# A change to a kernel

A Trainium2 kernel in Tile for eight cores. Each change is traced through the code before it is run; then its result is given, and at the end why.

## The inputs

From the reference program:

~~~python
D_MODEL = 2048
BATCH = 1
SEQ = 256
DEPTH = 1
GRID_W = 64
CTX_LEN = 256
CONV_WIDTH = D_MODEL // 2
CONV_TAPS = 3
N_DIFF_HEADS = 8
DIFF_HEAD_DIM = 64
ATTN_WIDTH = N_DIFF_HEADS * 2 * DIFF_HEAD_DIM
ROPE_THETA = 10000.0
AXIS_ROT = DIFF_HEAD_DIM // 2
Q_BLOCK = 128
RMS_EPS = 1e-6
QK_SCALE = DIFF_HEAD_DIM ** -0.5
A_OFF = 0
Q_OFF = A_OFF + 4 * CONV_WIDTH
K_OFF = Q_OFF + ATTN_WIDTH
V_OFF = K_OFF + ATTN_WIDTH
ZB_OFF = V_OFF + ATTN_WIDTH
G_OFF = ZB_OFF + ATTN_WIDTH
PROJ_COLS = G_OFF + 2 * D_MODEL
kernel_name = "hybrid_shortconv_diffattn_dit_block"
_drawn_inputs = setup_float32
def setup_float32(seed: int = 0) -> dict:
    key = jax.random.key(0)
    ks = jax.random.split(key, 14)
    f32 = jnp.float32
    x = jax.random.normal(ks[0], (BATCH, SEQ, D_MODEL), f32)
    c = jax.random.normal(ks[1], (BATCH, D_MODEL), f32)
    ctx = jax.random.normal(ks[2], (BATCH, CTX_LEN, D_MODEL), f32)
    c_ctx = jax.random.normal(ks[3], (D_MODEL,), f32)
    w_ada = jax.random.normal(ks[4], (DEPTH, D_MODEL, 3 * D_MODEL), f32) * (0.5 * D_MODEL ** -0.5)
    b_ada = jax.random.normal(ks[5], (DEPTH, 3 * D_MODEL), f32) * 0.01
    w_in = jax.random.normal(ks[6], (DEPTH, D_MODEL, PROJ_COLS), f32) * (D_MODEL ** -0.5)
    conv_w = jax.random.normal(ks[7], (DEPTH, CONV_TAPS, CONV_WIDTH), f32) * (CONV_TAPS ** -0.5)
    diff_lambda = jax.random.normal(ks[8], (DEPTH, 4, DIFF_HEAD_DIM), f32) * 0.1
    subln_w = 1.0 + 0.01 * jax.random.normal(ks[9], (DEPTH, 2 * DIFF_HEAD_DIM), f32)
    w_out_a = jax.random.normal(ks[10], (DEPTH, CONV_WIDTH, D_MODEL), f32) * (CONV_WIDTH ** -0.5)
    w_out_b = jax.random.normal(ks[11], (DEPTH, ATTN_WIDTH, D_MODEL), f32) * (ATTN_WIDTH ** -0.5)
    w_o = jax.random.normal(ks[12], (DEPTH, D_MODEL, D_MODEL), f32) * (D_MODEL ** -0.5)
    final_norm_w = 1.0 + 0.01 * jax.random.normal(ks[13], (D_MODEL,), f32)
    return {"x": x, "c": c, "ctx": ctx, "c_ctx": c_ctx, "w_ada": w_ada, "b_ada": b_ada,
            "w_in": w_in, "conv_w": conv_w, "diff_lambda": diff_lambda, "subln_w": subln_w,
            "w_out_a": w_out_a, "w_out_b": w_out_b, "w_o": w_o, "final_norm_w": final_norm_w}
def setup_float32(seed=0):
    import zlib
    import numpy as np
    out = dict(_drawn_inputs(seed))
    spreads = {}
    factors = {'b_ada': 7.352, 'diff_lambda': 8.0, 'subln_w': 8.0, 'final_norm_w': 5.563}
    for name, (base, spread) in spreads.items():
        noise = np.random.default_rng([zlib.crc32(name.encode()), seed]).standard_normal(out[name].shape)
        drawn = base * np.exp(spread * noise) if base else spread * noise
        out[name] = __import__('jax').numpy.asarray(drawn.astype(out[name].dtype))
    for name, factor in factors.items():
        out[name] = (out[name] * factor).astype(out[name].dtype)
    return out
def setup_inputs():
    return {k: jnp.asarray(v).astype(jnp.bfloat16) for k, v in setup_float32(0).items()}
~~~

## The kernel

This version passes the check below.

~~~python
import math
import numpy as np
import concourse.bass as bass
from concourse import mybir
from concourse.kernels.custom_comms.operand import DstId, remote_transfer
from concourse.libnrt import PhysicalAddress, get_dma_mask_from_physical, logical_to_physical_core_id
P = 128
D = 2048
KT = 16
T = 256
CW = 1024
Q_OFF = 4096
K_OFF = 5120
V_OFF = 6144
ZB_OFF = 7168
G_OFF = 8192
EPS = 1e-6
LAM_INIT = 0.8 - 0.6 * math.exp(0.0)
QK = 64 ** -0.5
LAG = 4
WARM = (10, 4, 1, 10, 8)
COLS = ("core_a", "core_b", "hbm")
def input_shard_spec():
    return {
        "x": (None, None, COLS),
        "ctx": (None, None, COLS),
        "conv_w": (None, None, COLS),
        "w_out_a": (None, None, COLS),
        "w_out_b": (None, None, COLS),
        "w_o": (None, None, COLS),
        "final_norm_w": (COLS,),
    }
def _tables():
    rows = T // 64
    row = np.repeat(np.arange(rows, dtype=np.float32), 64)
    col = np.tile(np.arange(64, dtype=np.float32), rows)
    inv = (10000.0 ** (-np.arange(0, 32, 2, dtype=np.float32) / 32)).astype(np.float32)
    ar, ac = row[:, None] * inv, col[:, None] * inv
    ang = np.concatenate([ar, ar, ac, ac], axis=-1)
    cos, sin = np.cos(ang).T, np.sin(ang).T
    cos = np.concatenate([cos, cos], 0)
    sin = np.concatenate([sin, sin], 0)
    rot = np.zeros((P, P), np.float32)
    for m in range(P):
        base, j = m // 32 * 32, m % 32
        if j < 16:
            rot[base + j + 16, m] = -1.0
        else:
            rot[base + j - 16, m] = 1.0
    return np.concatenate([cos, sin, rot], 1).astype(mybir.dt.np(mybir.dt.bfloat16))
def _peers(arm):
    node = arm.node_id_4 & 1
    base = arm.logical - arm.logical % 8
    return [logical_to_physical_core_id(base + r, node) for r in range(8)], arm.logical % 8
def _engines(src, dst, n, taken=0):
    free = get_dma_mask_from_physical(src, dst) & ~taken
    mine = [e for e in range(15, -1, -1) if free >> e & 1][:n]
    assert len(mine) == n
    return sum(1 << e for e in mine)
def kernel(tc, ins, outs):
    nc = tc.nc
    bf, f32, i32 = mybir.dt.bfloat16, mybir.dt.float32, mybir.dt.int32
    A = mybir.AluOpType
    F = mybir.ActivationFunctionType
    E = mybir.EngineType
    X = mybir.AxisListType.X
    out = outs[0]
    w_in, w_ada, w_o = ins["w_in"][0], ins["w_ada"][0], ins["w_o"][0]
    w_oa, w_ob = ins["w_out_a"][0], ins["w_out_b"][0]
    V, S, G, SY, TE = nc.vector, nc.scalar, nc.gpsimd, nc.sync, nc.tensor
    table = nc.inline_tensor(_tables(), name="rope_tab")
    eye = nc.inline_tensor(np.concatenate([np.eye(P), np.ones((P, P))], 1).astype(mybir.dt.np(mybir.dt.bfloat16)), name="eye_tab")
    with (
        tc.sbuf_pool(name="sb", bufs=1) as sb,
        tc.psum_pool(name="pmm", bufs=3) as pmm,
        tc.psum_pool(name="pst", bufs=3) as pst,
        tc.psum_pool(name="ptr", bufs=2) as ptr,
    ):
        def tl(name, shape, dt=bf, tag=None):
            return sb.tile(shape, dt, name=name, tag=tag or name)
        def mm_tile():
            return pmm.tile([P, 512], f32, name="mm")
        def tr_tile():
            return ptr.tile([P, 1024], bf, name="tr")
        def after(i, *deps):
            for d in deps:
                tc.add_manual_dep(i.ins, d.ins.name, mybir.DependencyInfo(mybir.DependencyClass.Sync, mybir.DependencyReason.DATA),
                                  reason="order of exchanges")
        def rsqrt16(m, name):
            a = tl(name + "_a", [P, 1], f32)
            y = tl(name + "_y", [P, 1], f32)
            V.tensor_scalar(y[:].bitcast(i32), m.bitcast(i32), -0.5, float(0x5F3759DF), A.mult, A.add)
            V.scalar_tensor_tensor(a[:], y[:], m, y[:], A.mult, A.mult)
            V.tensor_scalar(y[:], a[:], -3.0, y[:], A.add, A.mult)
            V.scalar_tensor_tensor(a[:], y[:], m, y[:], A.mult, A.mult)
            V.tensor_scalar(y[:], a[:], -12.0, y[:], A.add, A.mult)
            return y
        bulk = []
        def load(dst, src):
            i = SY.dma_start(out=dst, in_=src)
            if len(bulk) >= LAG:
                after(i, bulk[-LAG])
            bulk.append(i)
            return i
        xc = tl("xc", [P, 2, 2, 256])
        cin = tl("cin", [P, 2, KT])
        tab = tl("tab", [P, 640])
        idt = tl("idt", [P, 256])
        ident, onesq = idt[:, 0:128], idt[:, 128:256]
        cosT, sinT, rot = tab[:, 0:256], tab[:, 256:512], tab[:, 512:640]
        ones = onesq[0:1, :]
        S.dma_start(out=xc[:, 0], in_=ins["x"][0].rearrange("(t p) c -> p t c", p=P))
        S.dma_start(out=xc[:, 1], in_=ins["ctx"][0].rearrange("(t p) c -> p t c", p=P))
        G.dma_start(out=cin[:, 0], in_=ins["c"][0].rearrange("(p k) -> p k", p=P))
        G.dma_start(out=cin[:, 1], in_=ins["c_ctx"][:].rearrange("(p k) -> p k", p=P))
        G.dma_start(out=idt[:], in_=eye[:, :])
        row = tl("row", [1, 256 + 128 + 256 + 768])
        dl_r, sub_r, fw_r, b_r = row[:, 0:256], row[:, 256:384], row[:, 384:640], row[:, 640:1408]
        cw = tl("cw", [3, P])
        pid = SY.partition_id()
        wada = tl("wada", [P, 3, KT, 256])
        wav = w_ada.rearrange("(p k) c -> p k c", p=P)
        def load_ada(s):
            off = (2048, 0, 4096)[s]
            for q in range(4):
                r = load(wada[:, s, 4 * q:4 * q + 4], wav[:, 4 * q:4 * q + 4, bass.ds(pid * 256 + off, 256)])
                if s == 1 and q == 0:
                    hold.append(r)
        hold = []
        load_ada(0)
        SY.dma_start(out=b_r.rearrange("o (s c) -> o s c", s=3),
                     in_=ins["b_ada"][:].rearrange("o (s c) -> o s c", s=3)[:, :, bass.ds(pid * 256, 256)])
        load_ada(1)
        wiv = w_in.rearrange("(k p) c -> p k c", p=P)
        par, pair = pid & 1, pid >> 1
        sec_off = [(Q_OFF, ZB_OFF), (K_OFF, V_OFF), (0, 1024), (2048, 3072)]
        wsec = []
        for i, (e, o) in enumerate(sec_off):
            w = tl(f"w_s{i}", [P, KT, 256])
            for q in range(4):
                if i < 2:
                    ks = slice(q % 2 * 8 + q // 2, q % 2 * 8 + 8, 2)
                else:
                    ks = slice(4 * q, 4 * q + 4)
                r = load(w[:, ks], wiv[:, ks, bass.ds(pair * 256 + par * (o - e) + e, 256)])
                if (i, q) == (0, 3):
                    hold.append(r)
                if (i, q) == (1, 3):
                    hold.append(r)
            wsec.append(w)
            if i == 1:
                SY.dma_start(out=tab[:], in_=table[:, :])
                SY.dma_start(out=dl_r, in_=ins["diff_lambda"].rearrange("l a b -> l (a b)"))
                SY.dma_start(out=sub_r, in_=ins["subln_w"][:, :])
                SY.dma_start(out=fw_r, in_=ins["final_norm_w"][:].unsqueeze(0))
                SY.dma_start(out=cw[:], in_=ins["conv_w"][0])
        wg = tl("wg", [P, 2, KT, 256])
        for s in range(2):
            for q in range(4):
                load(wg[:, s, 4 * q:4 * q + 4], wiv[:, 4 * q:4 * q + 4, bass.ds(pid * 256 + G_OFF + s * D, 256)])
        load_ada(2)
        wo = tl("wo", [P, KT, 256])
        for q in range(4):
            load(wo[:, 4 * q:4 * q + 4], w_o.rearrange("(k p) c -> p k c", p=P)[:, 4 * q:4 * q + 4])
        wout = tl("wout", [P, 2, 8, 256])
        for s, w in ((0, w_oa), (1, w_ob)):
            for q in range(2):
                load(wout[:, s, 4 * q:4 * q + 4], w.rearrange("(k p) c -> p k c", p=P)[:, 4 * q:4 * q + 4])
        xres = xc[:, 0]
        ss_m = tl("ss_m", [P, 4], f32)
        ss_e = tl("ss_e", [P, 8, 4], f32)
        h_m = [[tl(f"h_m{w}{i}", [P, 256]) for i in range(2)] for w in range(2)]
        h_e = [[tl(f"h_e{w}{i}", [P, 8, 256]) for i in range(2)] for w in range(2)]
        e1 = tl("e1", [P, 2, 768])
        e2 = tl("e2", [P, 2, 512])
        d1 = tl("d1", [P, 2, 768])
        d2 = tl("d2", [P, 2, 512])
        ua_m = tl("ua_m", [P, T])
        ua_e = tl("ua_e", [P, 8, T])
        ub_m = [tl(f"ub_m{i}", [P, P]) for i in range(2)]
        ub_e = [tl(f"ub_e{i}", [P, 8, P]) for i in range(2)]
        m_m = [tl(f"m_m{i}", [P, 2, P]) for i in range(2)]
        m_e = [tl(f"m_e{i}", [P, 8, 2 * P]) for i in range(2)]
        z_m = [tl(f"z_m{i}", [P, 256]) for i in range(2)]
        z_e = [tl(f"z_e{i}", [P, 8, 256]) for i in range(2)]
        s_m = [tl(f"s_m{i}", [P, 1], f32) for i in range(2)]
        s_e = [tl(f"s_e{i}", [P, 8, 1], f32) for i in range(2)]
        shared = [ss_e, *h_e[0], *h_e[1], d1, d2, ua_e, *ub_e, *m_e, *z_e, *s_e]
        wz = tl("wz", [P, 384])
        V.memset(wz[:], 0.0)
        tiny = tl("tiny", [P, 9], f32)
        V.memset(tiny[:], EPS / 8)
        eps8 = tiny[:, 0:8]
        S.activation(tiny[:, 8:9], tiny[:, 8:9], F.Tanh)
        for t in z_e:
            V.memset(t[:], 0.0)
        with (
            tc.collective(replica_groups=[list(range(8))], shared_outs=[t[:] for t in shared], sems=16) as cc,
            tc.manual_schedule(engines={E.PE, E.DVE, E.Activation, E.Pool}),
        ):
            sems = iter(cc.sems)
            def gather(dst, src):
                s = next(sems)
                inc = cc.remote_dma_broadcast_einops(dst, src, remote_sem=s, repeat="R p f -> S p R f")
                cc.wait_inc(s, inc, acquire=[dst])
            def pair_swap(dst, src):
                s = next(sems)
                for arm in tc.SwitchCoreId([E.Pool], n=256):
                    phys, me = _peers(arm)
                    taken, transfers = 0, []
                    for t in range(2):
                        to = phys[me - me % 2 + t]
                        mask = _engines(arm.pa.phys, to, 8, taken)
                        taken |= mask
                        pa = PhysicalAddress.from_phys(to)
                        transfers.append(remote_transfer(dst_ids=[DstId(rid=arm.pa.rid, pnc=pa.pnc)], dma_engine_mask=mask,
                                                         remote_sem=s.sem, src=src[:, t], dst=dst[:, me % 2]))
                    cc.remote_dma_fused(transfers)
                cc.wait_inc(s, 16, acquire=[dst[:]])
            def to_rank0(dst, src):
                s = next(sems)
                for arm in tc.SwitchCoreId([E.Pool], n=256):
                    phys, me = _peers(arm)
                    mask = _engines(arm.pa.phys, phys[0], 8)
                    cc.remote_dma(dst[:, me], src[:], remote_sem=s, pid=PhysicalAddress.from_phys(phys[0]).pnc,
                                  routing_id=arm.pa.rid, dma_engine_mask=mask)
                    if me == 0:
                        cc.wait_inc(s, 64, acquire=[dst[:]])
            def warm(n):
                p = mm_tile()
                for i in range(n):
                    TE.matmul(p[:, 0:256], wz[:, 0:128], wz[:, 128:384], start=True, stop=True)
            for w in range(2):
                for t in range(2):
                    sq = tl(f"sq{w}{t}", [P, 256])
                    o = ss_m[:, 2 * w + t:2 * w + t + 1]
                    if t:
                        sums = [S.activation(sq[:], xc[:, w, t], F.Square, accum_out=o)]
                    else:
                        sums_v = V.scalar_tensor_tensor(sq[:], xc[:, w, t], 1.0, xc[:, w, t], A.mult, A.mult, accum_out=o)
            after(hold[0], sums[0], sums_v)
            gather(ss_e[:], ss_m[:])
            th = tl("th_c", [P, 2, KT], f32)
            S.activation(th[:], cin[:], F.Tanh, scale=0.5)
            sc_f = tl("sc_f", [P, 2, KT], f32)
            V.scalar_tensor_tensor(sc_f[:], th[:], 1.0, cin[:], A.add, A.mult)
            sc = tl("sc", [P, KT, 2])
            V.tensor_scalar(sc[:].rearrange("p k c -> p c k"), sc_f[:], 0.5, None, A.mult)
            pa = mm_tile()
            mod_m = tl("mod_m", [P, 8], f32)
            def ada_cols(s):
                def o(t):
                    return pa[:, (s * 2 + t) * 2:(s * 2 + t) * 2 + 2]
                TE.matmul(pa[:, s * 4:s * 4 + 4], wz[:, 0:128], wz[:, 128:132], start=True, stop=False)
                for k in range(KT):
                    for t in range(2):
                        TE.matmul(o(t), wada[:, s, k, t * 128:t * 128 + 128], sc[:, k, :], start=False, stop=False)
                    if k == 7:
                        for t in range(2):
                            TE.matmul(o(t), b_r[:, (1 - s) * 256 + t * 128:(1 - s) * 256 + t * 128 + 128], ones[:, 0:2], start=False, stop=False)
                TE.matmul(pa[:, s * 4:s * 4 + 4], wz[:, 0:128], wz[:, 128:132], start=False, stop=True)
            warm(WARM[0])
            ada_cols(0)
            warm(WARM[1])
            ms = tl("ms", [P, 4], f32)
            V.tensor_reduce(ms[:], ss_e[:].rearrange("p r c -> p c r"), X, A.add)
            V.tensor_scalar(ms[:], ms[:], 1.0 / D, EPS, A.mult, A.add)
            ry = tl("ry", [P, 4], f32)
            ra = tl("ra", [P, 4], f32)
            V.tensor_scalar(ry[:].bitcast(i32), ms[:].bitcast(i32), -0.5, float(0x5F3759DF), A.mult, A.add)
            for c in (-3.0, -12.0):
                V.tensor_tensor(ra[:], ry[:], ry[:], A.mult)
                V.tensor_tensor(ra[:], ra[:], ms[:], A.mult)
                V.scalar_tensor_tensor(ry[:], ra[:], c, ry[:], A.add, A.mult)
            xn = tl("xn", [P, 2, 2, 256])
            for w in range(2):
                for t in range(2):
                    V.tensor_scalar(xn[:, w, t], xc[:, w, t], ry[:, 2 * w + t:2 * w + t + 1], 1.0 / 16, A.mult, A.mult)
            V.tensor_scalar(mod_m[:, 0:4], pa[:, 0:4], 1.0, None, A.add)
            xT = []
            for w in range(2):
                pt = tr_tile()
                for i in range(2):
                    for t in range(2):
                        TE.transpose(pt[:, (i * 2 + t) * 128:(i * 2 + t + 1) * 128], xn[:, w, t, i * 128:(i + 1) * 128], ident)
                xT.append(pt)
            warm(WARM[2])
            ada_cols(1)
            mod_ready = V.tensor_copy(mod_m[:, 4:8], pa[:, 4:8])
            def modulate(w, i, eng):
                o, src = h_m[w][i][:], xT[w][:, i * 256:(i + 1) * 256]
                a, b = mod_m[:, i * 2 + w:i * 2 + w + 1], mod_m[:, 4 + i * 2 + w:4 + i * 2 + w + 1]
                if eng is S:
                    return S.activation(o, src, F.Identity, scale=a, bias=b)
                return V.tensor_scalar(o, src, a, b, A.mult, A.add)
            modulate(0, 0, V)
            modulate(0, 1, S)
            for i in range(2):
                gather(h_e[0][i][:], h_m[0][i][:])
            after(hold[1], mod_ready)
            for i in range(2):
                after(modulate(1, i, V), hold[1])
                gather(h_e[1][i][:], h_m[1][i][:])
            warm(WARM[3])
            def hk(w, k):
                return h_e[w][k % 2][:, k // 2]
            KO = [*range(0, KT, 2), *range(1, KT, 2)]
            def project(ws, t, w, o):
                for k in KO:
                    TE.matmul(o, ws[:, k, t * 128:(t + 1) * 128], hk(w, k), start=(k == KO[0]), stop=(k == KO[-1]))
            ps = [mm_tile(), mm_tile()]
            for k in KO:
                for t in range(2):
                    TE.matmul(ps[t][:, 0:256], wsec[0][:, k, t * 128:(t + 1) * 128], hk(0, k), start=(k == KO[0]), stop=(k == KO[-1]))
            for t in range(2):
                S.copy(e1[:, t, 0:256], ps[t][:, 0:256])
            ps = [mm_tile(), mm_tile()]
            for k in KO:
                for t in range(2):
                    TE.matmul(ps[t][:, 0:256], wsec[1][:, k, t * 128:(t + 1) * 128], hk(0, k), start=(k == KO[0]), stop=(k == KO[-1]))
            for t in range(2):
                S.copy(e1[:, t, 256:512], ps[t][:, 0:256])
            for t in range(2):
                p = mm_tile()
                project(wsec[1], t, 1, p[:, 0:256])
                S.copy(e1[:, t, 512:768], p[:, 0:256])
            pair_swap(d1, e1)
            q_r, k_r, zb, vT = d1[:, 0, 0:256], d1[:, 0, 256:768], d1[:, 1, 0:256], d1[:, 1, 256:768]
            pc = mm_tile()
            TE.matmul(pc[:, 0:3], cw[:], ident[0:3, 0:3], start=True, stop=True)
            TE.matmul(pc[:, 4:5], sub_r, ones[:, 0:1], start=True, stop=True)
            cst = tl("cst", [P, 8], f32)
            V.tensor_scalar(cst[:, 0:3], pc[:, 0:3], 0.5, None, A.mult)
            V.tensor_scalar(cst[:, 4:5], pc[:, 4:5], 0.5 * (1.0 - LAM_INIT), None, A.mult)
            pl = mm_tile()
            TE.matmul(pl[:, 0:256], ones, dl_r, start=True, stop=True)
            TE.matmul(pl[:, 256:512], ones, fw_r, start=True, stop=True)
            dl = tl("dl", [P, 256], f32)
            S.copy(dl[:], pl[:, 0:256])
            fw = tl("fw", [P, 256], f32)
            S.copy(fw[:], pl[:, 256:512])
            dls = tl("dls", [P, 4], f32)
            dlj = tl("dlj", [P, 64], f32)
            V.scalar_tensor_tensor(dlj[:], dl[:, 0:64], 1.0, dl[:, 64:128], A.mult, A.mult, accum_out=dls[:, 0:1])
            V.scalar_tensor_tensor(dlj[:], dl[:, 128:192], 1.0, dl[:, 192:256], A.mult, A.mult, accum_out=dls[:, 1:2])
            S.activation(dls[:, 2:4], dls[:, 0:2], F.Exp)
            lam = tl("lam", [P, 1], f32)
            V.tensor_scalar(lam[:], dls[:, 2:3], dls[:, 3:4], LAM_INIT, A.subtract, A.add)
            def sec_half(i, t, mid=None):
                p = mm_tile()
                for j, k in enumerate(KO):
                    TE.matmul(p[:, 0:256], wsec[i][:, k, t * 128:(t + 1) * 128], hk(0, k), start=(j == 0), stop=(j == KT - 1))
                    if mid and j == 7:
                        mid()
                S.copy(e2[:, t, (i - 2) * 256:(i - 1) * 256], p[:, 0:256])
            qk = {}
            tzb = tl("tzb", [P, 256])
            szb = tl("szb", [P, 256])
            vv = tl("vv", [P, 4, 128])
            def rope_v():
                parts = []
                pr = mm_tile()
                for j, (n, src, f) in enumerate((("k", k_r, 1.0), ("q", q_r, QK))):
                    TE.matmul(pr[:, j * 256:j * 256 + 256], rot, src[:, 0:256], start=True, stop=True)
                    t1 = tl(n + "_t1", [P, 256])
                    V.scalar_tensor_tensor(t1[:], src[:, 0:256], f, cosT, A.mult, A.mult)
                    parts.append((n, t1, pr[:, j * 256:j * 256 + 256], f))
                for n, t1, pj, f in parts:
                    t2 = tl(n + "_t2", [P, 256])
                    o = tl(n + "_o", [P, 256])
                    V.scalar_tensor_tensor(t2[:], pj, f, sinT, A.mult, A.mult)
                    V.tensor_tensor(o[:], t1[:], t2[:], A.add)
                    qk[n] = o
                pt = tr_tile()
                for i in range(4):
                    TE.transpose(pt[:, i * 128:(i + 1) * 128], vT[:, i * 128:(i + 1) * 128], ident)
                S.activation(tzb[:], zb, F.Tanh, scale=0.5)
                S.copy(vv[:].rearrange("p a b -> p (a b)"), pt[:, 0:512])
            sec_half(2, 0)
            sec_half(2, 1, rope_v)
            sm = tl("sm", [P, 2, 2], f32)
            nm = tl("nm", [P, 2, 2], f32)
            prob = tl("prob", [P, 2, 2, 512])
            def scores(qt, c):
                st = pst.tile([P, 512], f32, name="st")
                lo, hi = c * 64, (c + 1) * 64
                qs = qk["q"][lo:hi, qt * 128:(qt + 1) * 128]
                TE.matmul(st[:, 0:256], qs, qk["k"][lo:hi, :], start=True, stop=True)
                TE.matmul(st[:, 256:512], qs, k_r[lo:hi, 256:512], start=True, stop=True)
                V.tensor_reduce(nm[:, qt, c:c + 1], st[:], X, A.max, negate=True)
                S.activation(prob[:, qt, c], st[:], F.Exp, bias=nm[:, qt, c:c + 1], accum_out=sm[:, qt, c:c + 1])
            def combine(qt):
                rc = tl(f"rc{qt}", [P, 2], f32)
                V.reciprocal(rc[:], sm[:, qt])
                V.tensor_scalar(rc[:, 1:2], rc[:, 1:2], lam[:], None, A.mult)
                b = tl(f"pb{qt}", [P, 512])
                V.tensor_scalar(b[:], prob[:, qt, 1], rc[:, 1:2], None, A.mult)
                a = tl(f"pa{qt}", [P, 512])
                V.scalar_tensor_tensor(a[:], prob[:, qt, 0], rc[:, 0:1], b[:], A.mult, A.subtract)
                return a
            def mixT(qt, a):
                pt = tr_tile()
                for i in range(4):
                    TE.transpose(pt[:, i * 128:(i + 1) * 128], a[:, i * 128:(i + 1) * 128], ident)
                aT = tl(f"aT{qt}", [P, 512])
                V.tensor_copy(aT[:], pt[:, 0:512])
                return aT
            def mixO(qt, aT):
                po = mm_tile()
                for i in range(4):
                    TE.matmul(po[:, 0:128], aT[:, i * 128:(i + 1) * 128], vv[:, i], start=(i == 0), stop=(i == 3))
                so = tl(f"so{qt}", [P, 2], f32)
                oj = tl(f"oj{qt}", [P, 128])
                S.activation(oj[:], po[:, 0:128], F.Square, accum_out=so[:, 0:1])
                of = tl(f"of{qt}", [P, 128], f32)
                S.copy(of[:], po[:, 0:128])
                return of, so
            def subln(qt, of, so):
                V.tensor_scalar(so[:, 1:2], so[:, 0:1], 1.0 / 128, EPS, A.mult, A.add)
                y = rsqrt16(so[:, 1:2], f"so{qt}")
                on = tl(f"on{qt}", [P, 128])
                V.tensor_scalar(on[:], of[:], y[:], 1.0 / 16, A.mult, A.mult)
                return on
            def ub(qt, on):
                pt = tr_tile()
                TE.transpose(pt[:, 0:128], on[:], ident)
                V.scalar_tensor_tensor(ub_m[qt][:], pt[:, 0:128], cst[:, 4:5], szb[:, qt * 128:(qt + 1) * 128], A.mult, A.mult)
                gather(ub_e[qt][:], ub_m[qt][:])
            tg = [tl(f"tg{s}", [P, 2, 256]) for s in range(2)]
            def gate_proj(s, ct):
                p = mm_tile()
                project(wg[:, s], ct, 0, p[:, 0:256])
                S.activation(tg[s][:, ct], p[:, 0:256], F.Tanh, scale=0.5)
            scores(0, 0)
            scores(0, 1)
            V.scalar_tensor_tensor(szb[:], tzb[:], 1.0, zb, A.add, A.mult)
            scores(1, 0)
            sec_half(3, 0)
            scores(1, 1)
            a0 = combine(0)
            aT0 = mixT(0, a0)
            sec_half(3, 1)
            pair_swap(d2, e2)
            a1 = combine(1)
            of0 = mixO(0, aT0)
            aT1 = mixT(1, a1)
            on0 = subln(0, *of0)
            gate_proj(0, 0)
            xa, gc, gb, za = d2[:, 0, 0:256], d2[:, 0, 256:512], d2[:, 1, 0:256], d2[:, 1, 256:512]
            u = tl("u", [P, 258])
            G.memset(u[:, 0:1], 0.0)
            G.memset(u[:, 257:258], 0.0)
            cy = tl("cy", [P, 256], f32)
            tza = tl("tza", [P, 256])
            sza = tl("sza", [P, 256])
            G.tensor_tensor(u[:, 1:257], xa, gc, A.mult)
            S.activation(tza[:], za, F.Tanh, scale=0.5)
            taps = [tl(f"tap{i}", [P, 256], f32) for i in range(3)]
            for i in range(3):
                G.tensor_scalar(taps[i][:], u[:, i:i + 256], cst[:, i:i + 1], None, A.mult)
            G.tensor_tensor(sza[:], gb, za, A.mult)
            G.tensor_tensor(cy[:], taps[0][:], taps[1][:], A.add)
            G.tensor_tensor(cy[:], cy[:], taps[2][:], A.add)
            G.tensor_tensor(cy[:], cy[:], sza[:], A.mult)
            of1 = mixO(1, aT1)
            on1 = subln(1, *of1)
            V.scalar_tensor_tensor(ua_m[:], tza[:], 1.0, cy[:], A.add, A.mult)
            gather(ua_e[:], ua_m[:])
            pgc = mm_tile()
            for t in range(2):
                TE.matmul(pgc[:, t:t + 1], b_r[:, 512 + t * 128:640 + t * 128], ones[:, 0:1], start=True, stop=False)
                for k in range(KT):
                    TE.matmul(pgc[:, t:t + 1], wada[:, 2, k, t * 128:t * 128 + 128], sc[:, k, 0:1], start=False, stop=(k == KT - 1))
            gcol = tl("gcol", [P, 2], f32)
            S.activation(gcol[:], pgc[:, 0:2], F.Copy, scale=0.5)
            gate_proj(0, 1)
            ub(0, on0)
            ub(1, on1)
            hl = []
            for t in range(2):
                hi = tl(f"g_hi{t}", [P, P])
                lo = tl(f"g_lo{t}", [P, P])
                V.tensor_scalar(hi[:], ident, gcol[:, t:t + 1], None, A.mult)
                V.scalar_tensor_tensor(lo[:], ident, gcol[:, t:t + 1], hi[:], A.mult, A.subtract)
                hl.append((hi, lo))
            gate_proj(1, 0)
            pgb = mm_tile()
            for t, (hi, lo) in enumerate(hl):
                TE.matmul(pgb[:, t * 128:(t + 1) * 128], onesq, hi[:], start=True, stop=False)
                TE.matmul(pgb[:, t * 128:(t + 1) * 128], onesq, lo[:], start=False, stop=True)
            gate = tl("gate", [P, 256])
            S.copy(gate[:], pgb[:, 0:256])
            gate_proj(1, 1)
            S.activation(tiny[:, 8:9], tg[1][:, 1, 0:1], F.Sqrt, scale=0.0)
            for q in range(4):
                V.tensor_tensor(wo[:, 4 * q:4 * q + 4], wo[:, 4 * q:4 * q + 4],
                                gate[:].unsqueeze(1).broadcast_to([P, 4, 256]), A.mult)
            for tt in range(2):
                hs = slice(tt * 128, (tt + 1) * 128)
                acc = []
                for s, src in ((0, ua_e[:, :, hs]), (1, ub_e[tt][:])):
                    p = mm_tile()
                    for ct in range(2):
                        for k in range(8):
                            TE.matmul(p[:, ct * 128:(ct + 1) * 128], wout[:, s, k, ct * 128:(ct + 1) * 128], src[:, k], start=(k == 0), stop=(k == 7))
                    m = tl(f"mg{s}{tt}", [P, 2, P], f32)
                    V.scalar_tensor_tensor(m[:], tg[s][:, :, hs], 1.0, p[:, 0:256].rearrange("p (c t) -> p c t", c=2), A.add, A.mult)
                    acc.append(m)
                V.tensor_tensor(m_m[tt][:], acc[0][:], acc[1][:], A.add)
                gather(m_e[tt][:], m_m[tt][:].rearrange("p c t -> p (c t)"))
            warm(WARM[4])
            zp = [mm_tile(), mm_tile()]
            for tt in range(2):
                TE.matmul(zp[tt][:, 0:256], ident, xres[:, tt], start=True, stop=False)
            for tt in range(2):
                for k in range(KT):
                    TE.matmul(zp[tt][:, 0:256], m_e[tt][:, k // 2, k % 2 * 128:(k % 2 + 1) * 128], wo[:, k],
                              start=False, stop=(k == KT - 1))
                zj = tl(f"zj{tt}", [P, 256], f32)
                V.tensor_tensor(z_m[tt][:], zp[tt][:, 0:256], fw[:], A.mult)
                to_rank0(z_e[tt], z_m[tt])
                S.activation(zj[:], zp[tt][:, 0:256], F.Square, accum_out=s_m[tt][:])
                gather(s_e[tt][:], s_m[tt][:])
            for tt in range(2):
                zs = tl(f"zs{tt}", [P, 11], f32)
                V.scalar_tensor_tensor(zs[:, 3:11], s_e[tt][:].rearrange("p r o -> p (r o)"), 1.0 / D, eps8, A.mult, A.add,
                                       accum_out=zs[:, 0:1])
                S.activation(zs[:, 1:2], zs[:, 0:1], F.Sqrt)
                V.reciprocal(zs[:, 2:3], zs[:, 1:2])
                fo = tl(f"fo{tt}", [P, 8, 256], tag=f"w_s{tt}")
                for hh in range(2):
                    V.tensor_scalar(fo[:, 4 * hh:4 * hh + 4], z_e[tt][:, 4 * hh:4 * hh + 4], zs[:, 2:3], None, A.mult)
                    SY.dma_start(out=out[0, tt * 128:(tt + 1) * 128, hh * 1024:(hh + 1) * 1024],
                                 in_=fo[:, 4 * hh:4 * hh + 4].rearrange("p r c -> p (r c)"))
~~~

## The check

Each version is built for the chip and then run in the instruction-level simulator with its race detector on. The run must end, and the outputs must be finite and agree with the reference within bounds. A version can fail by a data race, a semaphore race, a deadlock, NaN or inf, wrong values, a read of memory that it has not written, or a refusal by the build. The simulator fills memory that was never written with NaN and refuses most reads of bytes that still belong to an earlier tile. Tile gives a tile its slot at its first write; tiles of one tag take their slots in the order in which the code first writes them, while other ready work may be reordered; a deadlock over slots is found when the kernel is built.

## Change 1, to the kernel above

~~~diff
--- before.py
+++ after.py
@@ -18,7 +18,7 @@
 LAM_INIT = 0.8 - 0.6 * math.exp(0.0)
 QK = 64 ** -0.5
 LAG = 4
-WARM = (10, 4, 1, 10, 8)
+WARM = (10, 4, 1, 16, 8)
 COLS = ("core_a", "core_b", "hbm")
 def input_shard_spec():
     return {
@@ -111,9 +111,10 @@
         ones = onesq[0:1, :]
         S.dma_start(out=xc[:, 0], in_=ins["x"][0].rearrange("(t p) c -> p t c", p=P))
         S.dma_start(out=xc[:, 1], in_=ins["ctx"][0].rearrange("(t p) c -> p t c", p=P))
+        z_e = [tl(f"z_e{i}", [P, 8, 256]) for i in range(2)]
+        G.memset(z_e[1][:, 3:8], 0.0)
         G.dma_start(out=cin[:, 0], in_=ins["c"][0].rearrange("(p k) -> p k", p=P))
         G.dma_start(out=cin[:, 1], in_=ins["c_ctx"][:].rearrange("(p k) -> p k", p=P))
-        G.dma_start(out=idt[:], in_=eye[:, :])
         row = tl("row", [1, 256 + 128 + 256 + 768])
         dl_r, sub_r, fw_r, b_r = row[:, 0:256], row[:, 256:384], row[:, 384:640], row[:, 640:1408]
         cw = tl("cw", [3, P])
@@ -128,6 +129,7 @@
                     hold.append(r)
         hold = []
         load_ada(0)
+        SY.dma_start(out=idt[:], in_=eye[:, :])
         SY.dma_start(out=b_r.rearrange("o (s c) -> o s c", s=3),
                      in_=ins["b_ada"][:].rearrange("o (s c) -> o s c", s=3)[:, :, bass.ds(pid * 256, 256)])
         load_ada(1)
@@ -149,11 +151,9 @@
                     hold.append(r)
             wsec.append(w)
             if i == 1:
-                SY.dma_start(out=tab[:], in_=table[:, :])
-                SY.dma_start(out=dl_r, in_=ins["diff_lambda"].rearrange("l a b -> l (a b)"))
-                SY.dma_start(out=sub_r, in_=ins["subln_w"][:, :])
-                SY.dma_start(out=fw_r, in_=ins["final_norm_w"][:].unsqueeze(0))
-                SY.dma_start(out=cw[:], in_=ins["conv_w"][0])
+                for d, src in ((tab[:], table[:, :]), (dl_r, ins["diff_lambda"].rearrange("l a b -> l (a b)")),
+                               (sub_r, ins["subln_w"][:, :]), (fw_r, ins["final_norm_w"][:].unsqueeze(0)), (cw[:], ins["conv_w"][0])):
+                    after(SY.dma_start(out=d, in_=src), r)
         wg = tl("wg", [P, 2, KT, 256])
         for s in range(2):
             for q in range(4):
@@ -182,18 +182,17 @@
         m_m = [tl(f"m_m{i}", [P, 2, P]) for i in range(2)]
         m_e = [tl(f"m_e{i}", [P, 8, 2 * P]) for i in range(2)]
         z_m = [tl(f"z_m{i}", [P, 256]) for i in range(2)]
-        z_e = [tl(f"z_e{i}", [P, 8, 256]) for i in range(2)]
         s_m = [tl(f"s_m{i}", [P, 1], f32) for i in range(2)]
         s_e = [tl(f"s_e{i}", [P, 8, 1], f32) for i in range(2)]
         shared = [ss_e, *h_e[0], *h_e[1], d1, d2, ua_e, *ub_e, *m_e, *z_e, *s_e]
         wz = tl("wz", [P, 384])
-        V.memset(wz[:], 0.0)
         tiny = tl("tiny", [P, 9], f32)
         V.memset(tiny[:], EPS / 8)
+        V.memset(wz[:], 0.0)
+        V.memset(z_e[0][:], 0.0)
+        V.memset(z_e[1][:, 0:3], 0.0)
         eps8 = tiny[:, 0:8]
         S.activation(tiny[:, 8:9], tiny[:, 8:9], F.Tanh)
-        for t in z_e:
-            V.memset(t[:], 0.0)
         with (
             tc.collective(replica_groups=[list(range(8))], shared_outs=[t[:] for t in shared], sems=16) as cc,
             tc.manual_schedule(engines={E.PE, E.DVE, E.Activation, E.Pool}),
@@ -286,14 +285,14 @@
                 xT.append(pt)
             warm(WARM[2])
             ada_cols(1)
-            mod_ready = V.tensor_copy(mod_m[:, 4:8], pa[:, 4:8])
             def modulate(w, i, eng):
                 o, src = h_m[w][i][:], xT[w][:, i * 256:(i + 1) * 256]
                 a, b = mod_m[:, i * 2 + w:i * 2 + w + 1], mod_m[:, 4 + i * 2 + w:4 + i * 2 + w + 1]
                 if eng is S:
                     return S.activation(o, src, F.Identity, scale=a, bias=b)
                 return V.tensor_scalar(o, src, a, b, A.mult, A.add)
-            modulate(0, 0, V)
+            S.copy(mod_m[:, 4:8], pa[:, 4:8])
+            mod_ready = V.scalar_tensor_tensor(h_m[0][0][:], xT[0][:, 0:256], mod_m[:, 0:1], pa[:, 4:5].broadcast_to([P, 256]), A.mult, A.add)
             modulate(0, 1, S)
             for i in range(2):
                 gather(h_e[0][i][:], h_m[0][i][:])
@@ -433,19 +432,19 @@
                 S.activation(tg[s][:, ct], p[:, 0:256], F.Tanh, scale=0.5)
             scores(0, 0)
             scores(0, 1)
-            V.scalar_tensor_tensor(szb[:], tzb[:], 1.0, zb, A.add, A.mult)
             scores(1, 0)
+            a0 = combine(0)
             sec_half(3, 0)
             scores(1, 1)
-            a0 = combine(0)
-            aT0 = mixT(0, a0)
+            V.scalar_tensor_tensor(szb[:], tzb[:], 1.0, zb, A.add, A.mult)
             sec_half(3, 1)
             pair_swap(d2, e2)
+            aT0 = mixT(0, a0)
             a1 = combine(1)
+            gate_proj(0, 0)
             of0 = mixO(0, aT0)
             aT1 = mixT(1, a1)
             on0 = subln(0, *of0)
-            gate_proj(0, 0)
             xa, gc, gb, za = d2[:, 0, 0:256], d2[:, 0, 256:512], d2[:, 1, 0:256], d2[:, 1, 256:512]
             u = tl("u", [P, 258])
             G.memset(u[:, 0:1], 0.0)
@@ -456,16 +455,15 @@
             G.tensor_tensor(u[:, 1:257], xa, gc, A.mult)
             S.activation(tza[:], za, F.Tanh, scale=0.5)
             taps = [tl(f"tap{i}", [P, 256], f32) for i in range(3)]
+            G.tensor_tensor(sza[:], gb, za, A.mult)
             for i in range(3):
-                G.tensor_scalar(taps[i][:], u[:, i:i + 256], cst[:, i:i + 1], None, A.mult)
-            G.tensor_tensor(sza[:], gb, za, A.mult)
+                S.activation(taps[i][:], u[:, i:i + 256], F.Copy, scale=cst[:, i:i + 1])
             G.tensor_tensor(cy[:], taps[0][:], taps[1][:], A.add)
             G.tensor_tensor(cy[:], cy[:], taps[2][:], A.add)
             G.tensor_tensor(cy[:], cy[:], sza[:], A.mult)
+            gate_proj(0, 1)
             of1 = mixO(1, aT1)
             on1 = subln(1, *of1)
-            V.scalar_tensor_tensor(ua_m[:], tza[:], 1.0, cy[:], A.add, A.mult)
-            gather(ua_e[:], ua_m[:])
             pgc = mm_tile()
             for t in range(2):
                 TE.matmul(pgc[:, t:t + 1], b_r[:, 512 + t * 128:640 + t * 128], ones[:, 0:1], start=True, stop=False)
@@ -473,9 +471,11 @@
                     TE.matmul(pgc[:, t:t + 1], wada[:, 2, k, t * 128:t * 128 + 128], sc[:, k, 0:1], start=False, stop=(k == KT - 1))
             gcol = tl("gcol", [P, 2], f32)
             S.activation(gcol[:], pgc[:, 0:2], F.Copy, scale=0.5)
-            gate_proj(0, 1)
             ub(0, on0)
+            gate_proj(1, 0)
             ub(1, on1)
+            V.scalar_tensor_tensor(ua_m[:], tza[:], 1.0, cy[:], A.add, A.mult)
+            gather(ua_e[:], ua_m[:])
             hl = []
             for t in range(2):
                 hi = tl(f"g_hi{t}", [P, P])
@@ -483,14 +483,13 @@
                 V.tensor_scalar(hi[:], ident, gcol[:, t:t + 1], None, A.mult)
                 V.scalar_tensor_tensor(lo[:], ident, gcol[:, t:t + 1], hi[:], A.mult, A.subtract)
                 hl.append((hi, lo))
-            gate_proj(1, 0)
+            gate_proj(1, 1)
             pgb = mm_tile()
             for t, (hi, lo) in enumerate(hl):
                 TE.matmul(pgb[:, t * 128:(t + 1) * 128], onesq, hi[:], start=True, stop=False)
                 TE.matmul(pgb[:, t * 128:(t + 1) * 128], onesq, lo[:], start=False, stop=True)
             gate = tl("gate", [P, 256])
             S.copy(gate[:], pgb[:, 0:256])
-            gate_proj(1, 1)
             S.activation(tiny[:, 8:9], tg[1][:, 1, 0:1], F.Sqrt, scale=0.0)
             for q in range(4):
                 V.tensor_tensor(wo[:, 4 * q:4 * q + 4], wo[:, 4 * q:4 * q + 4],
~~~

### Trace

1. Hunks in order.
- `WARM[3]` 10 to 16: six more matmuls into one `mm` tile.
- `z_e` declared earlier; `G.memset(z_e[1][:, 3:8], 0.0)` added; the `idt` load moves from the G queue to SY, after `load_ada(0)`.
- Five small loads (`tab`, `dl_r`, `sub_r`, `fw_r`, `cw`) get `after(..., r)`.
- `wz` memset moves behind `tiny`; the `z_e` zeroing on V becomes `z_e[0][:]` and `z_e[1][:, 0:3]`.
- `mod_m[:, 4:8]` is copied by S; `modulate(0, 0, V)` becomes a `scalar_tensor_tensor` on `xT[0]`, `mod_m[:, 0:1]`, `pa[:, 4:5]`; `mod_ready` now names it.
- Attention reorder: `combine(0)`, `szb`, `mixT(0)`, `gate_proj(0, 0)` move; tags `mm`, `st`, `tr`.
- `taps` move from G to S; `sza` moves up; `gate_proj(0, 1)`, `(1, 0)`, `(1, 1)` move earlier; `ua_m` and its gather move after `ub(1, on1)`.

2. Zeroing of `z_e`. `z_e[1]` is [128, 8, 256]; G writes slots 3..7, V writes slots 0..2, so all eight are covered and the ranges are disjoint. `z_e[0][:]` is written whole. All three memsets stand before `tc.collective(...)`, whose `shared_outs` still lists `*z_e`. G on an SBUF operand is legal. On ranks 1..7 the final `V.tensor_scalar(fo..., z_e[tt][:, 4*hh:4*hh+4]...)` reads zeros, never unwritten bytes.

3. `idt` load. Source `eye` and destination are both bf16, so no cast is needed and the SY queue can carry it. It is not in `bulk`, so the `LAG` chain is unchanged. First reader: the bias matmul at `k == 7` of `ada_cols(0)` through `ones[:, 0:2]`, traced after the DMA, so Tile orders the read behind the write.

4. Small loads. At `i == 1`, after the `q` loop, `r` is the load for `(1, 3)`, which is `hold[2]`. `hold[2]` receives no `after` edge itself, but it chains by `bulk[-4]`: indices are ada0 0..3, ada1 4..7, sec0 8..11, sec1 12..15. Load 15 waits on 11, which is `hold[1]`, and `after(hold[1], mod_ready)` makes that wait on the new V instruction. Can this close a cycle? `mod_ready` needs `xT[0]`, `mod_m[:, 0:1]`, `pa`, which need `xc`, `cin`, `idt`, `b_r`, loads 0..7. `idt` and `b_r` are issued before load 4. None of the five small loads feeds them; their readers (`pc`, `pl`, `rope_v`) come after the `wsec[1]` projections on PE. The chain runs forward only.

5. The new modulate instruction:
`V.scalar_tensor_tensor(h_m[0][0][:], xT[0][:, 0:256], mod_m[:, 0:1], pa[:, 4:5].broadcast_to([P, 256]), A.mult, A.add)`.
Arithmetic first. With `w = 0, i = 0` the old operands were `a = mod_m[:, 0:1]`, `b = mod_m[:, 4:5]`, and `mod_m[:, 4:8]` was a copy of `pa[:, 4:8]`, so `pa[:, 4:5]` is the right shift column. `ada_cols(1)` closes that group with `stop=True` before the read.

6. Where do the operands live? `xT[w]` is `pt = tr_tile()`, from `ptr = tc.psum_pool(...)`: PSUM, bf16. `pa = mm_tile()` is from `pmm`: PSUM, f32. `mod_m[:, 0:1]` is an SBUF pointer scalar. In the old line, `V.tensor_scalar(o, src, a, b, ...)`, only `src` was a tensor and the shift was a [P, 1] pointer scalar in SBUF. In the new line the shift occupies the second tensor position, broadcast to [128, 256]; it is a streamed tensor input with step 0, not a pointer scalar. The Trainium skill, PSUM — Partial Sum Buffer, states that a VectorE instruction may take at most one tensor input from PSUM, that with two the second is read as zeros without an error, and that only pointer scalars and two named match pairs are exempt. This instruction has two PSUM tensor inputs, in different banks (`tr` and `mm`), and falls under no exemption. It is traced unconditionally on all eight cores. The operand set is one the hardware rules do not allow.

7. Consequence in either case. If the rule is enforced when the kernel is built, the version stops at this line. If it were lowered as written and read as the chip reads it, `h_m[0][0]` would lack the shift for the first 128 channels of each core's shard, that is slots `k = 0, 2, ..., 14` of `hk(0, k)`, half of the contraction in every projection. The shift includes `b_ada` scaled to about 0.07 plus a `w_ada` term of order 0.3, against normalised inputs of order 1, which is far beyond rounding. The builder's own check is not printed.

8. Bank of `pa`. `S.copy(mod_m[:, 4:8], pa[:, 4:8])` and the V instruction read the same bank of one tile from two engines; Tile serialises same-bank pairs of two engines within a tensor, and the edge runs S to V in trace order. `modulate(0, 1, S)` reads `xT[0][:, 256:512]`, same bank as V's read, as before the change. `mod_m[:, 6:7]` is written by the S copy ahead of it; `modulate(1, i, V)` reads columns 5 and 7, both inside 4:8.

9. `mm` slots, three bufs, from `rope_v` on. Order of first writes: sec(2,1) tile and `pr`, sec(3,0), sec(3,1), gate(0,0), `po` 0, gate(0,1), `po` 1, `pgc`, gate(1,0), gate(1,1), `pgb`. Each tile's last reader (`S.copy`, `S.activation`) is traced directly after its matmuls, so every slot wait points backward. `st`: four tiles on three slots; the fourth waits on the Exp of `scores(0, 0)`, earlier on S. `tr`, two slots: V-transpose, `mixT(0)`, `mixT(1)`, `ub(0)`, `ub(1)`, each read right after its write. `warm(16)` uses `start=True, stop=True` into `p[:, 0:256]` of one tile, within a bank.

10. Moved reads. `combine(0)` reads `sm[:, 0]`, `prob[:, 0]`, written by `scores(0, 0)` and `(0, 1)` above it, and `lam`, written earlier. `szb` is written before `ub(0, on0)`. `tg[0]` and `tg[1]` get both `ct` halves before the output loop, and `tg[1][:, 1, 0:1]` is written by `gate_proj(1, 1)`, now above the Sqrt line. `ua_m` follows the last `cy` write, and `gather(ua_e...)` precedes the read of `ua_e[:, :, hs]`. The count of `next(sems)` calls stays at 16: 1 + 4 + 2 + 3 + 2 + 2 + 2, in the same order on every core.

11. Taps on S: `F.Copy, scale=cst[:, i:i + 1]` with an f32 per-partition scale, bf16 input `u[:, i:i+256]` at element-aligned offsets 0, 2, 4 bytes, f32 output in SBUF. `u` columns 0, 1..256, 257 are all written by G above; `i = 2` ends at column 257. The Trainium skill, ScalarE activation tables, notes special operand handling for Copy without giving its content, so this is a minor second candidate for refusal, later in trace order than step 6.

12. Weighing. Steps 2 to 4 and 8 to 10 close on quoted lines. The fault of step 6 is certain on every schedule and is a static property of one instruction: two PSUM tensor inputs on VectorE. Such a rule is met before anything runs, so refusal by the build ranks first; wrong values through the lost shift (step 7) rank second. The forecast is a refusal at the new `scalar_tensor_tensor`.

Verdict before the run: the build refuses it (chance of passing: 6 in 100).

### Result

The version was refused by the build.

~~~text
AssertionError: scalar_tensor_tensor: in0 and in1 cannot both be in PSUM; an instruction reads at most one non-scalar input from PSUM (copy one to SBUF first)
~~~

## Trying a fix

Step 6 found it: in0 of the message is `xT[0][:, 0:256]`, a `tr` tile, and in1 is the broadcast `pa[:, 4:5]`, an `mm` tile. The repair can bring that shift through SBUF as a pointer scalar, with V independent of S's copy.

~~~diff
--- before.py
+++ after.py
@@ -292,6 +292,7 @@
                     return S.activation(o, src, F.Identity, scale=a, bias=b)
                 return V.tensor_scalar(o, src, a, b, A.mult, A.add)
-            S.copy(mod_m[:, 4:8], pa[:, 4:8])
-            mod_ready = V.scalar_tensor_tensor(h_m[0][0][:], xT[0][:, 0:256], mod_m[:, 0:1], pa[:, 4:5].broadcast_to([P, 256]), A.mult, A.add)
+            V.tensor_copy(mod_m[:, 4:5], pa[:, 4:5])
+            S.copy(mod_m[:, 5:8], pa[:, 5:8])
+            mod_ready = modulate(0, 0, V)
             modulate(0, 1, S)
             for i in range(2):
~~~

`modulate(0, 0, V)` has one PSUM tensor input, and both of its scalars lie in `mod_m`. The copies fill columns 4 and 5 to 7 once each, ahead of every reader. No other printed Vector line has two PSUM tensors. The refusal may have hidden a later one, chiefly `F.Copy` with a per-partition scale on the taps, or a fault in the reordered tail; passing is still likelier. Chance of passing: 86 in 100.

The patched version passed the check.

The run confirms that the build accepts one PSUM tensor with both scalars in `mod_m`; the patched version was not run on a chip. The patch cures the fault. It gives up V's direct read of `pa` inside the modulate, and both copies read the same bank of `pa`, so S's copy now waits for V's. No run tested the other hunks alone, so none of them is proven separately.

## Why change 1 failed

The deciding rule is that a VectorE instruction reads at most one non-scalar input from PSUM. It stands in the build's message and in the Trainium skill, PSUM — Partial Sum Buffer, which exempts pointer scalars. Before the change `modulate(0, 0, V)` was protected because its shift, `mod_m[:, 4:5]`, was an SBUF pointer scalar, which left `src` as the single PSUM input.

On a chip. The build refuses this version, so no program exists and nothing reaches a chip.

The trace in hindsight. The forecast was right. Step 6 decided it: it placed `xT[0]` and `pa` in PSUM pools and classed the broadcast column as a tensor input. Step 12 rested on the unprinted builder check, as step 7 admitted; the message settles that the check exists.

Step 7 is right in "a `w_ada` term of order 0.3": silu of a unit normal has rms about 0.6, and 2048 terms with weights 0.5/√2048 give about 0.5 × 0.6 = 0.3, so the figure holds. It overstates in "every projection": the context projection `project(wsec[1], t, 1, ...)` reads `hk(1, k)`, which `h_m[0][0]` does not feed. Step 9 slips on `pr`: its last reader is `V.scalar_tensor_tensor(t2[:], pj, f, sinT, ...)`, not an S instruction; that read is still traced before the slot is reused. Neither slip touches the verdict. The wrong-values branch of step 7 is not run.

Step 11's doubt about `F.Copy, scale=cst[:, i:i + 1]` is closed for the check: the patched version keeps that line.

To carry over. When a change feeds a matmul result straight into a two-input VectorE instruction to skip a copy, look up the pool of each tensor operand: at most one may be in PSUM, and a `broadcast_to` column counts as a tensor, not as a pointer scalar.
